# A change to a kernel

A Trainium2 kernel in Tile. Each change is traced through the code before it is run; then its result is given, and at the end why.

## The inputs

From the reference program:

~~~python
D_MODEL = 1024
BATCH = 1
SEQ = 1024
DEPTH = 1
HEAD_DIM = 64
N_Q_HEADS = 8
N_KV_HEADS = 2
Q_REP = N_Q_HEADS // N_KV_HEADS
ATTN_WIDTH = N_Q_HEADS * HEAD_DIM
KV_WIDTH = N_KV_HEADS * HEAD_DIM
WINDOW = 128
ATTN_BLOCK = 128
N_GMLP_GROUPS = 8
GMLP_WIDTH = D_MODEL - ATTN_WIDTH
GMLP_GROUP_DIM = GMLP_WIDTH // N_GMLP_GROUPS
CHUNK = 128
MIX_WIDTH = ATTN_WIDTH + GMLP_WIDTH
IN_WIDTH = ATTN_WIDTH + 2 * KV_WIDTH + 2 * GMLP_WIDTH
N_EXPERTS = 32
TOP_K = 4
D_FF = D_MODEL
SWIGLU_LIMIT = 7.0
SWIGLU_ALPHA = 1.702
MOE_BLOCK = 128
LN_EPS = 1e-5
DEEPNORM_ALPHA = (2.0 * DEPTH) ** 0.25
DEEPNORM_BETA = (8.0 * DEPTH) ** -0.25
NEG_INF = -1e30
kernel_name = "hybrid_swa_sink_gmlp_moe_deepnorm"
~~~

The reference program's inputs, by name, type and shape:

~~~text
x: float32 [1, 1024, 1024]
w_in: float32 [1, 1024, 1792]
b_in: float32 [1, 1792]
sinks: float32 [1, 8]
ln_v_g: float32 [1, 512]
ln_v_b: float32 [1, 512]
w_spatial: float32 [1, 8, 128, 128]
b_spatial: float32 [1, 8, 128]
w_out: float32 [1, 1024, 1024]
b_out: float32 [1, 1024]
ln1_g: float32 [1, 1024]
ln1_b: float32 [1, 1024]
w_router: float32 [1, 1024, 32]
b_router: float32 [1, 32]
w_gate: float32 [1, 32, 1024, 1024]
b_gate: float32 [1, 32, 1024]
w_up: float32 [1, 32, 1024, 1024]
b_up: float32 [1, 32, 1024]
w_down: float32 [1, 32, 1024, 1024]
b_down: float32 [1, 32, 1024]
ln2_g: float32 [1, 1024]
ln2_b: float32 [1, 1024]
~~~

## The kernel

This version passes the check below. Parts that the changes do not touch are left out, as marked.

~~~python
import math
from contextlib import ExitStack
import concourse.bass as bass
import concourse.tile as tile
from concourse import mybir
from concourse._compat import with_exitstack
F32 = mybir.dt.float32
F32R = mybir.dt.float32r
F16 = mybir.dt.float16
I32 = mybir.dt.int32
AF = mybir.ActivationFunctionType
OP = mybir.AluOpType
AX = mybir.AxisListType
PSUM = bass.MemoryType.PSUM
DRAM = bass.MemoryType.DRAM
S, D, NB = 1024, 1024, 8
ALPHA = 2.0 ** 0.25
EPS = 1e-5
NEG = -1e30
SENT = -3.0e38
BIG = 3.0e38
NE = 32
# ... lines 23 to 27 left out
XB, WB, RB, GB, LALD = 1, 3, 6, 4, (2, 4)
# ... lines 29 to 32 left out
class Layer:
    def __init__(self, tc, ctx, a):
        self.tc, self.nc, self.a = tc, tc.nc, a
        self.base = ctx.enter_context(tc.tile_pool(name="base", bufs=1))
        self.dram = ctx.enter_context(tc.tile_pool(name="dram", bufs=1, space=DRAM))
    def consts(self):
        nc, p, a = self.nc, self.base, self.a
        self.iden = p.tile([128, 128], F32, name="iden")
        ones = p.tile([128, 128], F32, name="ones")
        nc.gpsimd.memset(ones, 1.0)
        nc.gpsimd.affine_select(self.iden, ones, pattern=[[-1, 128]], compare_op=OP.is_equal, fill=0.0,
                                base=0, channel_multiplier=1)
        self.amask = p.tile([128, 2, 128], F32, name="amask")
        nc.gpsimd.memset(self.amask, 0.0)
        nc.gpsimd.affine_select(self.amask[:, 0], self.amask[:, 0], pattern=[[1, 128]], compare_op=OP.is_gt,
                                fill=NEG, base=0, channel_multiplier=-1)
        nc.gpsimd.affine_select(self.amask[:, 1], self.amask[:, 1], pattern=[[-1, 128]], compare_op=OP.is_ge,
                                fill=NEG, base=0, channel_multiplier=1)
# ... lines 51 to 54 left out
        self.mhalf = p.tile([128, 8], F32, name="mhalf")
# ... lines 56 to 61 left out
        nc.gpsimd.affine_select(self.below, self.ones16, pattern=[[1, 128]], compare_op=OP.is_gt, fill=0.0,
                                base=0, channel_multiplier=-1)
        self.iota1 = p.tile([128, 256], F16, name="iota1")
        nc.gpsimd.iota(self.iota1, pattern=[[1, 256]], base=1, channel_multiplier=0,
                       allow_small_or_imprecise_dtypes=True)
        self.dummy = p.tile([128, 2], F32, name="dummy")
        nc.gpsimd.iota(self.dummy[:, 0:1], pattern=[[1, 1]], base=S, channel_multiplier=1,
                       allow_small_or_imprecise_dtypes=True)
        nc.gpsimd.tensor_scalar(self.dummy[:, 1:2], self.dummy[:, 0:1], -1.0, None, op0=OP.mult)
        self.tri = p.tile([96, 32], F32, name="tri")
        self.ibd = p.tile([96, 96], F32, name="ibd")
        nc.sync.dma_start(self.ibd, a["slots"])
        for g in range(3):
            gs = slice(32 * g, 32 * g + 32)
            nc.gpsimd.affine_select(self.tri[gs], ones[gs, 0:32], pattern=[[-1, 32]], compare_op=OP.is_gt,
                                    fill=0.0, base=0, channel_multiplier=1)
        self.ecol = p.tile([32, 1], F16, name="ecol")
        nc.gpsimd.iota(self.ecol, pattern=[[1, 1]], base=0, channel_multiplier=1,
                       allow_small_or_imprecise_dtypes=True)
        self.LG = p.tile([128, NB, 36], F32, name="LG")
        nc.gpsimd.memset(self.LG, SENT)
        self.T8 = p.tile([128, NB, 8], F32, name="T8")
        nc.gpsimd.memset(self.T8, SENT)
        self.M = p.tile([128, NB, NE], F16, name="M")
        self.cum = p.tile([128, NB + 1, NE], F16, name="cum")
        nc.gpsimd.memset(self.cum[:, 0], 0.0)
        self.TS = p.tile([96, NB, 128], F16, name="TS")
        self.FH = p.tile([128, NB], F32, name="FH")
# ... lines 90 to 289 stand in the diff
            nc.vector.tensor_add(st[:, 4], st[:, 3], st[:, 2])
            nc.vector.reciprocal(st[:, 4], st[:, 4])
# ... lines 292 to 299 stand in the diff
                for z in range(2):
# ... lines 301 to 341 stand in the diff
            nc.vector.tensor_add(x[:, cs], PO.pop((b, n)), x[:, cs])
            if n == 0:
                HT[b] = pb.tile([128, 2, 6], F32, name="bn", bufs=2), pb.tile([128, 4], F32, name="mv", bufs=2)
            nc.vector.bn_stats(HT[b][0][:, n], x[:, cs])
            if n:
                self.scale1(*HT[b])
        def norm1(b):
            x = XB[b]
            st, mv = HT.pop(b)
            self.scale2(mv)
# ... lines 352 to 387 stand in the diff
            lg = self.LG[:, b, 0:NE]
            nc.vector.tensor_add(lg, p2[:, :32], brow)
            t8 = pb.tile([128, 8], F32, name="t8", bufs=2)
            nc.vector.max(t8, lg)
            gt = pb.tile([128, 44], F32, name="gt", bufs=1)
            nc.vector.tensor_scalar(gt[:, 32:33], t8[:, 0:1], -1.0, None, op0=OP.mult)
            nc.scalar.activation(gt[:, 0:32], lg, AF.Exp, bias=gt[:, 32:33])
            nc.scalar.activation(gt[:, 36:40], t8[:, 0:4], AF.Exp, bias=gt[:, 32:33], accum_out=gt[:, 33:34])
            nc.vector.tensor_copy(self.T8[:, b, 0:4], t8[:, 0:4])
            mr = pb.tile([128, 36], F32, name="mr", bufs=2)
            nc.vector.match_replace(out=mr, in_to_replace=self.T8[:, b], in_values=self.LG[:, b], imm_value=BIG)
            mk = self.M[:, b]
            nc.vector.tensor_scalar(mk, mr[:, 0:NE], 1.0e38, None, op0=OP.is_gt)
            nc.vector.tensor_add(self.cum[:, b + 1], self.cum[:, b], mk)
            TK[b] = gt
        def route4(b):
            gt, mk = TK.pop(b), self.M[:, b]
            p3 = ps.tile([128, 512], F32, name="psc", bufs=2)
            nc.tensor.matmul(p3[:, :32], self.below, mk, start=True, stop=False)
            nc.tensor.matmul(p3[:, :32], self.ones16, self.cum[:, b], start=False, stop=True)
            nc.vector.reciprocal(gt[:, 34:35], gt[:, 33:34])
            nc.vector.scalar_tensor_tensor(gt[:, 0:32], gt[:, 0:32], gt[:, 34:35], mk, op0=OP.mult, op1=OP.mult)
            sk = TK[b] = pb.tile([128, 96], F16, name="sk", bufs=2)
            nc.vector.tensor_copy(sk[:, 32:64], gt[:, 0:32])
            nc.vector.tensor_sub(gt[:, 0:32], gt[:, 0:32], sk[:, 32:64])
            nc.vector.tensor_scalar(sk[:, 64:96], gt[:, 0:32], G2S, None, op0=OP.mult)
            nc.vector.scalar_tensor_tensor(sk[:, 0:32], p3[:, :32], 1.0, mk, op0=OP.add, op1=OP.mult)
        def route5(b):
# ... lines 416 to 455 stand in the diff
        nc.gpsimd.memset(self.V[:, :, :, 1:2], 1.0)
        nc.gpsimd.iota(self.V[:, :, :, 0:1], pattern=[[128, NB], [0, NE], [0, 1]], base=0, channel_multiplier=1,
                       allow_small_or_imprecise_dtypes=True)
        self.PP = p.tile([128, NB, NE], F16, name="PP")
        w = p.tile([96, 8], F32, name="rkw")
        row = p.tile([128, NE], F32, name="crow")
        tot = p.tile([128, 3, NE], F16, name="tot")
        nc.vector.tensor_copy(tot, self.cum[:, NB:NB + 1].to_broadcast([128, 3, NE]))
        pr = ps.tile([128, 512], F32, name="pr", bufs=2)
        nc.tensor.matmul(pr[:, :NE], self.ones16, tot[:, 0], start=True, stop=True)
        nc.tensor.matmul(pr[:96, 64:65], tot.rearrange("p a e -> p (a e)"), self.ones16[:, 0:1], start=True, stop=True)
        nc.vector.tensor_copy(row, pr[:, :NE])
        nc.vector.tensor_copy(w[:, 0:1], pr[:96, 64:65])
        eq = p.tile([96, NE], F32, name="eq")
        nc.vector.scalar_tensor_tensor(eq, row[:96], w[:, 0:1], self.tri, op0=OP.is_equal, op1=OP.mult)
        nc.vector.scalar_tensor_tensor(eq, row[:96], w[:, 0:1], eq, op0=OP.is_gt, op1=OP.add,
                                       accum_out=w[:, 1:2])
        perm = p.tile([96, 96], F16, name="perm")
        nc.vector.tensor_scalar(perm, self.ibd, w[:, 1:2], None, op0=OP.is_equal)
        cnt = p.tile([32, 1], F16, name="cnt")
        nc.vector.tensor_copy(cnt, w[:32, 0:1])
        pe = ps.tile([128, 512], F32, name="pr", bufs=2)
# ... lines 478 to 488 left out
        for g in range(2):
            pv = ps.tile([128, 4, 128], F32, name="pv", bufs=2)
# ... lines 491 to 495 left out
    def moe(self):
        tc, nc, a, pm, ps = self.tc, self.nc, self.a, self.pw, self.psm
# ... lines 498 to 506 left out
        def rows_of(j):
            oh = OH.pop(j)
            pt = ps.tile([128, 512], F32, name="pt", bufs=2)
# ... lines 510 to 513 left out
        def index(j):
            for o, m in subs(j):
                t = pm.tile([128, 4], F32, name="ixf", bufs=4)
                nc.vector.tensor_copy(t[:m], PT.pop((j, o))[:m])
                ix = IDX[j, o] = pm.tile([128, 1], I32, name="ix", bufs=16)
                nc.vector.scalar_tensor_tensor(t[:m, 0:1], t[:m, 1:2], self.dummy[:m, 1:2], t[:m, 0:1],
                                               op0=OP.mult, op1=OP.add)
                nc.vector.tensor_scalar(ix[:m], t[:m, 0:1], self.dummy[:m, 0:1], None, op0=OP.add)
                gw = GW[j, o] = pm.tile([128, 1], F32, name="gw", bufs=16)
                nc.vector.scalar_tensor_tensor(gw[:m], t[:m, 3:4], 1.0 / G2S, t[:m, 2:3], op0=OP.mult, op1=OP.add)
# ... lines 524 to 528 left out
        XP = {}
        def xpose(j, o, m):
# ... lines 531 to 533 left out
            for z in range(2):
                pt = XP[j, o, z] = ps.tile([128, 8, 128], F16, name="pt", bufs=2)
# ... lines 536 to 541 left out
        pieces, at = [], {}
# ... lines 543 to 553 left out
        RAW, W, OH, PT, PG = {}, {}, {}, {}, {}
        nfl = [0]
        self.FL = self.pm.tile([128, NFL], F32, name="FL")
        def load(i):
            if not 0 <= i < len(pieces):
                return
            kind, j, hf = pieces[i]
# ... lines 561 to 568 left out
                w = RAW[i, z] = pm.tile([128, 4, 512], F32, name="raw", bufs=RB)
# ... lines 570 to 585 left out
        def bc(t, c0, nf, n):
            return t[:, c0:c0 + nf, None].to_broadcast([128, nf, n])
# ... lines 588 to 630 left out
        YP = {}
        def turn(j, o, m):
            for g in range(2):
                pt = YP[j, o, g] = ps.tile([128, 4, 128], F32, name="pt", bufs=2)
                for i in range(4):
                    nc.tensor.transpose(pt[:m, i], YT[j][:, 4 * g + i, o:o + m], self.iden)
# ... lines 637 to 698 left out
    def rescue(self):
        tc, nc, a, pm = self.tc, self.nc, self.a, self.pm
        with tc.tile_pool(name="psq", bufs=1, space=PSUM) as ps:
# ... lines 702 to 708 left out
            pt = ps.tile([128, 512], F32, name="pa", bufs=1)
# ... lines 710 to 719 left out
        with tc.If(some > 0):
            with tc.tile_pool(name="rq", bufs=1) as p, tc.tile_pool(name="psq2", bufs=1, space=PSUM) as ps:
# ... lines 722 to 742 left out
                with tc.For_i(0, NE, 1) as j:
# ... lines 744 to 747 left out
                    at = p.tile([128, 1], F32, name="at")
# ... lines 749 to 752 left out
                    nk = nc.values_load(nblk[0:1, bass.ds(j, 1)], min_val=0, max_val=NB)
# ... lines 754 to 756 left out
    def block(self, p, ps, vj, pj, at, e, bi):
# ... lines 758 to 760 left out
        nc.vector.tensor_scalar(at, at, 128.0, None, op0=OP.add)
# ... lines 762 to 764 left out
        pt = ps.tile([128, 512], F32, name="pa", bufs=1)
# ... lines 766 to 774 left out
        x = p.tile([128, D], F32, name="xr")
        nc.gpsimd.indirect_dma_start(out=x, out_offset=None, in_=self.h32,
                                     in_offset=bass.IndirectOffsetOnAxis(ap=ix, axis=0))
        def turn(src, name):
            dst = p.tile([128, NB, 128], F32, name=name)
            for g in range(2):
                pp = ps.tile([128, 4, 128], F32, name="pb", bufs=2)
                for i in range(4):
                    nc.tensor.transpose(pp[:, i], src(4 * g + i), self.iden)
                nc.vector.tensor_copy(dst[:, 4 * g:4 * g + 4], pp)
            return dst
        def product(kind, hf, rhs, name):
            w = p.tile([128, 8, 512], F32, name="w", bufs=2)
            nc.sync.dma_start(w, a["w_" + kind][bass.ds(e, 1), hf].rearrange("o p k c -> p (o k) c"))
            pp = ps.tile([128, 4, 128], F32, name=name, bufs=1)
# ... lines 790 to 793 left out
        def bc(c):
            return bi[:, c:c + 4, None].to_broadcast([128, 4, 128])
        xT = turn(lambda i: x[:, 128 * i:128 * i + 128], "xT")
        hid = p.tile([128, 8, 128], F32, name="hd")
        for hf in range(2):
            pg = product("g", hf, xT, "pg")
# ... lines 800 to 817 left out
    def final(self):
        nc, a, p = self.nc, self.a, self.pf
        x = [p.tile([128, D], F32, name=f"x{b}") for b in range(NB)]
        st = p.tile([128, NB, 2, 6], F32, name="bn")
# ... lines 822 to 830 left out
        def scale(b):
# ... lines 832 to 834 left out
            else:
                nc.vector.tensor_scalar(col(3, b), col(0, b), col(2, b), -1.0, op0=OP.mult, op1=OP.mult)
                nc.scalar.activation(x[b], x[b], AF.Identity, scale=col(2, b), bias=col(3, b))
        def mul(b):
            if b not in self.BY_DVE:
                nc.vector.tensor_mul(x[b], x[b], self.l2g)
        def add(b):
# ... lines 842 to 844 left out
        for b in range(NB):
            nc.sync.dma_start(x[b], self.acc[128 * b:128 * b + 128])
        for i in range(NB + 3):
            for f, d in ((stats, 0), (scale, 1), (mul, 2), (add, 3)):
                if 0 <= i - d < NB:
                    f(i - d)
    def scale1(self, st, mv):
        nc = self.nc
        nc.vector.bn_aggr(mv[:, 0:2], st)
        nc.vector.tensor_scalar(mv[:, 1:2], mv[:, 1:2], EPS, None, op0=OP.add)
        nc.gpsimd.tensor_tensor(mv[:, 2:3], mv[:, 1:2], self.mhalf[:, 0:1], op=OP.pow)
    def scale2(self, mv):
        self.nc.vector.tensor_scalar(mv[:, 3:4], mv[:, 0:1], mv[:, 2:3], -1.0, op0=OP.mult, op1=OP.mult)
    def run(self):
# ... lines 859 to 870 stand in the diff
                self.l2g = self.pm.tile([128, D], F32, name="l2g")
                self.l2b = self.pm.tile([128, D], F32, name="l2b")
                with tc.tile_pool(name="pw", bufs=1) as self.pw, tc.tile_pool(name="psm", bufs=1, space=PSUM) as self.psm:
                    self.moe()
                with tc.tile_pool(name="pf", bufs=1) as self.pf:
                    self.final()
                    self.rescue()
@with_exitstack
def hybrid_layer(ctx, tc, a):
    Layer(tc, ctx, a).run()
def lay(x, w_in, b_in, sinks, ln_v_g, ln_v_b, w_spatial, b_spatial, w_out, b_out, ln1_g, ln1_b, w_router, b_router, w_gate, b_gate,
        w_up, b_up, w_down, b_down, ln2_g, ln2_b):
    import numpy as np
    c = np.ascontiguousarray
# ... lines 885 to 899 stand in the diff
    d["bs_rep"] = c(np.repeat(b_spatial[0].reshape(4, 2, 128).transpose(1, 0, 2), 64, axis=0))
    rows = np.concatenate([qperm, np.arange(512, 1024)])
    d["w_o"] = c(w_out[0][rows].reshape(8, 128, 8, 128).transpose(2, 1, 0, 3))
    d["b_out"], d["ln1_g"], d["ln1_b"], d["b_router"] = c(b_out), c(ln1_g), c(ln1_b), c(b_router)
    d["w_r"] = c(w_router[0].reshape(8, 128, 32).transpose(1, 0, 2))
    for n, w in (("w_g", w_gate), ("w_u", w_up), ("w_d", w_down)):
        d[n] = c(w[0].reshape(NE, 8, 128, 2, 512).transpose(0, 3, 2, 1, 4))
    bias = np.stack([b_gate[0], b_up[0], b_down[0]], 1).reshape(NE, 24, 128)
    d["b_e"] = c(bias.transpose(0, 2, 1))
    slots = np.full((3, 32, 3, NE), -1.0, np.float32)
    for g in range(3):
        slots[g, :, g] = ORDER
    d["slots"] = slots.reshape(96, 96)
    d["ln2_g"], d["ln2_b"] = c(ln2_g), c(ln2_b)
    return d
def kernel(**inputs):
    import numpy as np
    import concourse.bacc as bacc
    from concourse.bass_utils import run_bass_kernel_spmd
    arrays = lay(**{k: np.asarray(v) for k, v in inputs.items()})
# ... lines 920 to 926 left out
~~~

## The check

Each version is built for the chip and then run in the instruction-level simulator with its race detector on. The run must end, and the outputs must be finite and agree with the reference within bounds. A version can fail by a data race, a semaphore race, a deadlock, NaN or inf, wrong values, a read of memory that it has not written, or a refusal by the build. The simulator fills memory that was never written with NaN and refuses most reads of bytes that still belong to an earlier tile. Tile gives a tile its slot at its first write; tiles of one tag take their slots in the order in which the code first writes them, while other ready work may be reordered; a deadlock over slots is found when the kernel is built.

## Change 1, to the kernel above

~~~diff
--- before.py
+++ after.py
@@ -90,200 +90,248 @@
         self.htab = self.dram.tile([S + 128, 2 * D], F16, name="htab")
         self.h32 = self.dram.tile([S + 128, D], F32, name="h32")
         self.acc = self.dram.tile([S + 128, D], F32, name="acc")
-    def load_consts_a(self):
-        nc, p, a = self.nc, self.keep, self.a
-        self.bT = p.tile([128, 9], F32, name="bT")
-        nc.gpsimd.dma_start(self.bT, a["b_t"])
-        self.sink = p.tile([128, 8], F32, name="sink")
-        nc.gpsimd.dma_start(self.sink, a["sink"].to_broadcast([128, 8]))
     def row(self, pool, name, n, eng=None):
         t = pool.tile([128, n], F32, name=name)
         (eng or self.nc.gpsimd).dma_start(t, self.a[name].to_broadcast([128, n]))
         return t
-    def phase_a(self):
+    def mixer(self):
         tc, nc, a = self.tc, self.nc, self.a
-        p = self.keep
-        pa = self.pa
-        ps = self.psa
-        self.q = p.tile([128, 4, S], F32, name="q")
-        self.kbd = p.tile([128, 2, S], F32, name="kbd")
-        self.v = p.tile([128, NB, 128], F32, name="v")
-        self.u = p.tile([128, 4, S], F32, name="u")
-        self.g = p.tile([128, NB, 512], F32, name="g")
+        keep = self.keep
+        self.q = keep.tile([128, 4, S], F32, name="q")
+        self.kbd = keep.tile([128, 2, S], F32, name="kbd")
+        self.v = keep.tile([128, NB, 128], F32, name="v")
+        self.u = keep.tile([128, 4, S], F32, name="u")
+        self.g = keep.tile([128, NB, 512], F32, name="g")
+        self.stages()
+        with ExitStack() as right:
+            def pool(n):
+                return right.enter_context(tc.tile_pool(name=n, bufs=1, side="right"))
+            self.px, self.pl, self.pwt = pool("px"), pool("pl"), pool("pwt")
+            raw = ExitStack()
+            self.prw = raw.enter_context(tc.tile_pool(name="prw", bufs=1, side="right"))
+            self.project(raw)
+        self.pb = self.left.enter_context(tc.tile_pool(name="pb", bufs=1))
+        self.blocks()
+    def project(self, raw):
+        tc, nc, a = self.tc, self.nc, self.a
+        px, pl, pwt, prw, ps = self.px, self.pl, self.pwt, self.prw, self.ps
         nc.gpsimd.memset(self.kbd[0:64, 1], 0.0)
         nc.gpsimd.memset(self.kbd[64:128, 0], 0.0)
-        zero = pa.tile([128, S], F32, name="zero")
+        ORD = ["q0", "q1", "q2", "q3", "k", "g0", "v", "g1", "u0", "u1", "u2", "u3"]
+        TCOL = {"q0": 0, "q1": 1, "q2": 2, "q3": 3, "k": 4, "v": 5, "u0": 6, "u1": 7, "u2": 8, "u3": 9}
+        seq = [(h, pc) for h in range(2) for pc in ORD]
+        RW, W, XR, xh, xl = {}, {}, {}, {}, {}
+        units = [(i, z) for i, (h, pc) in enumerate(seq) for z in range(1 if pc in TCOL else 2)]
+        def load_w(n):
+            i, z = units[n]
+            pc = seq[i][1]
+            t = RW[n] = prw.tile([128, 8, 128] if pc in TCOL else [128, 4, 256], F32, name="rw", bufs=5)
+            nc.sync.dma_start(t, a["w_t"][TCOL[pc]] if pc in TCOL else a["w_m"][int(pc[1]), z])
+        def split_w(n):
+            t = RW.pop(n)
+            s = list(t.shape)
+            wh = pwt.tile(s, F32R, name="wh", bufs=3)
+            wl = pwt.tile(s, F32R, name="wl", bufs=3)
+            m = s[1] // 2
+            for k in (slice(0, m), slice(m, 2 * m)):
+                nc.scalar.activation(wh[:, k], t[:, k], AF.Copy)
+                nc.vector.tensor_sub(wl[:, k], t[:, k], wh[:, k].bitcast(F32))
+            W.setdefault(units[n][0], []).append((wh, wl))
+        def load_x(h, k):
+            t = XR[h, k] = prw.tile([128, 2, 512], F32, name="rw", bufs=5)
+            nc.sync.dma_start(t, a["x_t"][h, :, k:k + 2])
+        def split_x(h, k):
+            r = XR[h, k & ~1][:, k & 1]
+            t = xh[h, k] = px.tile([128, 512], F32R, name="xh", bufs=10)
+            nc.scalar.activation(t, r, AF.Copy)
+            l = xl[h, k] = px.tile([128, 512], F32R, name="xl", bufs=10)
+            nc.vector.tensor_sub(l, r, t.bitcast(F32))
+        def t_mm(i):
+            h = seq[i][0]
+            (wh, wl), = W.pop(i)
+            pt = ps.tile([128, 512], F32, name="psp", bufs=2)
+            for k in range(8):
+                nc.tensor.matmul(pt, wh[:, k], xh[h, k], start=(k == 0), stop=False)
+                nc.tensor.matmul(pt, wh[:, k], xl[h, k], start=False, stop=False)
+                nc.tensor.matmul(pt, wl[:, k], xh[h, k], start=False, stop=(k == 7))
+            return pt
+        def t_out(i, pt):
+            h, pc = seq[i]
+            c = TCOL[pc]
+            hs = slice(512 * h, 512 * h + 512)
+            if pc[0] == "q":
+                nc.scalar.activation(self.q[:, c, hs], pt, AF.Identity, bias=self.bT[:, c:c + 1])
+            elif pc == "k":
+                for z in range(2):
+                    zs = slice(64 * z, 64 * z + 64)
+                    nc.vector.tensor_scalar(self.kbd[zs, z, hs], pt[zs], self.bT[zs, c:c + 1], None, op0=OP.add)
+            elif pc == "v":
+                vt = pl.tile([128, 4, 128], F32, name="vt", bufs=1)
+                nc.scalar.activation(vt.rearrange("p a b -> p (a b)"), pt, AF.Identity, bias=self.bT[:, c:c + 1])
+                def back():
+                    pv = ps.tile([128, 4, 128], F32, name="pst", bufs=2)
+                    for t in range(4):
+                        nc.tensor.transpose(pv[:, t], vt[:, t], self.iden)
+                    nc.vector.tensor_copy(self.v[:, 4 * h:4 * h + 4], pv)
+                slots.setdefault(i + 1, []).append(back)
+            else:
+                nc.scalar.activation(self.u[:, c - 6, hs], pt, AF.Gelu_apprx_tanh, bias=self.bT[:, c:c + 1])
+        def m_block(i, t, w):
+            h, pc = seq[i]
+            b, n = 4 * h + t, int(pc[1])
+            pm = ps.tile([128, 512], F32, name="psp", bufs=2)
+            ts = slice(128 * t, 128 * t + 128)
+            for k in range(8):
+                wh, wl = w[k // 4]
+                nc.tensor.matmul(pm[:, :256], xh[h, k][:, ts], wh[:, k % 4], start=(k == 0), stop=False)
+                nc.tensor.matmul(pm[:, :256], xl[h, k][:, ts], wh[:, k % 4], start=False, stop=False)
+                nc.tensor.matmul(pm[:, :256], xh[h, k][:, ts], wl[:, k % 4], start=False, stop=(k == 7))
+            g = self.g[:, b, 256 * n:256 * n + 256]
+            nc.vector.tensor_add(g, pm[:, :256], self.bvg[:, 256 * n:256 * n + 256])
+            nc.scalar.activation(g, g, AF.Gelu_apprx_tanh)
+        LN = {}
+        def bc(x):
+            return x[:, :, None].to_broadcast([128, 8, 64])
+        def ln1(b):
+            g = self.g[:, b].rearrange("p (a d) -> p a d", d=64)
+            st = pl.tile([128, 4, 8], F32, name="lnst", bufs=4)
+            sq = pl.tile([128, 8, 64], F32, name="lnsq", bufs=2)
+            LN[b] = g, st, sq
+            nc.vector.tensor_reduce(st[:, 0], g, axis=AX.X, op=OP.add)
+            nc.vector.tensor_scalar(st[:, 1], st[:, 0], 1.0 / 64, None, op0=OP.mult)
+            nc.vector.tensor_sub(g, g, bc(st[:, 1]))
+            nc.scalar.activation(sq, g, AF.Square)
+        def ln2(b):
+            g, st, sq = LN[b]
+            nc.vector.tensor_reduce(st[:, 2], sq, axis=AX.X, op=OP.add)
+            nc.vector.tensor_scalar(st[:, 2], st[:, 2], 1.0 / 64, EPS, op0=OP.mult, op1=OP.add)
+            nc.gpsimd.tensor_tensor(st[:, 3], st[:, 2], self.mhalf, op=OP.pow)
+        def ln3(b):
+            g, st, sq = LN.pop(b)
+            nc.vector.tensor_mul(g, g, bc(st[:, 3]))
+            nc.gpsimd.tensor_mul(self.g[:, b], self.g[:, b], self.lvg)
+            nc.gpsimd.tensor_add(self.g[:, b], self.g[:, b], self.lvb)
+        slots = {}
+        def later(i, f, *x):
+            slots.setdefault(i, []).append(lambda: f(*x))
+        P = len(ORD)
+        for h in range(2):
+            i0 = P * h + ORD.index("g1") + 1
+            for j in range(2):
+                for b in (4 * h + 2 * j, 4 * h + 2 * j + 1):
+                    later(i0 + j, ln1, b)
+                    later(i0 + j + 1, ln2, b)
+                    later(i0 + j + 2, ln3, b)
+            slots[i0 + 1].sort(key=lambda f: 0)
+        for f, i in ((lambda: self.softmax(0), P + 1), (lambda: self.weigh(0), P + 2), (lambda: self.gate(0), P + 4),
+                     (lambda: self.turn(0), P + 3), (lambda: self.attend_mm(0), P + 5), (lambda: self.attend_ml(0), P + 5)):
+            slots.setdefault(i, []).append(f)
+        load_w(0)
+        for k in range(0, 8, 2):
+            load_x(0, k)
+        self.small_loads(pl)
+        split_w(0)
+        for k in range(8):
+            split_x(0, k)
+        for u in (1, 2):
+            load_w(u)
+            split_w(u)
+        load_w(3)
+        load_w(4)
+        n, nu = len(seq), len(units)
+        su, lu = 3, 5
+        for i, (h, pc) in enumerate(seq):
+            if i == P - 2:
+                split_x(1, 0)
+                split_x(1, 1)
+            if pc in TCOL:
+                pt = t_mm(i)
+                t_out(i, pt)
+            else:
+                w = W.pop(i)
+                for t in range(4):
+                    m_block(i, t, w)
+            if i == P - 1:
+                for k in range(2, 8):
+                    split_x(1, k)
+            while su < nu and units[su - 3][0] <= i:
+                split_w(su)
+                su += 1
+                if lu < nu:
+                    load_w(lu)
+                    lu += 1
+                    if units[lu - 1][0] in (P - 1, P) and units[lu - 1][1] == 0:
+                        k0 = 4 * (units[lu - 1][0] - P + 1)
+                        load_x(1, k0)
+                        load_x(1, k0 + 2)
+                if su == nu:
+                    raw.close()
+                    self.start_out()
+            for f in slots.pop(i, []):
+                f()
+        for i in sorted(slots):
+            for f in slots[i]:
+                f()
+    def small_loads(self, pl):
+        nc, a, p = self.nc, self.a, self.pk
+        self.bvg = self.row(pl, "b_g", 512)
+        self.lvg = self.row(pl, "ln_vg", 512)
+        self.lvb = self.row(pl, "ln_vb", 512)
+        zero = p.tile([128, 4, 2, 256], F32, name="s", bufs=1).rearrange("p a b c -> p (a b c)")[:, :D]
         nc.gpsimd.memset(zero, 0.0)
         nc.gpsimd.dma_start(self.htab[S:], zero.bitcast(F16))
         nc.gpsimd.dma_start(self.h32[S:], zero)
         nc.gpsimd.dma_start(self.acc[S:], zero)
-        xh, xl = {}, {}
-        def load_x(h):
-            xr = pa.tile([128, 8, 512], F32, name="raw", bufs=1)
-            for k in range(0, 8, 2):
-                nc.sync.dma_start(xr[:, k:k + 2], a["x_t"][h, :, k:k + 2])
-            return xr
-        def split_x(h, xr, k):
-            t = pa.tile([128, 512], F32R, name="xh", bufs=10)
-            nc.scalar.activation(t, xr[:, k], AF.Copy)
-            xh[h, k] = t
-            l = pa.tile([128, 512], F32R, name="xl", bufs=10)
-            nc.vector.tensor_sub(l, xr[:, k], t.bitcast(F32))
-            xl[h, k] = l
-        def load_w(pc):
-            kind, c0, n = pc
-            if kind == "T":
-                w = pa.tile([128, 8, 128 * n], F32, name="rw", bufs=2)
-                for i in range(n):
-                    nc.sync.dma_start(w[:, :, 128 * i:128 * i + 128], a["w_t"][c0 + i])
-            else:
-                w = pa.tile([128, 8, 320], F32, name="rw", bufs=2)
-                nc.sync.dma_start(w, a["w_m"][c0])
-            return w
-        def split_w(pc, w):
-            n = w.shape[2]
-            wh = pa.tile([128, 8, n], F32R, name="wh", bufs=2)
-            wl = pa.tile([128, 8, n], F32R, name="wl", bufs=2)
-            for k in range(0, 8, 4):
-                nc.scalar.activation(wh[:, k:k + 4], w[:, k:k + 4], AF.Copy)
-                nc.vector.tensor_sub(wl[:, k:k + 4], w[:, k:k + 4], wh[:, k:k + 4].bitcast(F32))
-            return wh, wl
-        PIECES = [("T", 0, 2), ("T", 2, 2), ("T", 4, 1), ("M", 0, 0), ("M", 1, 0), ("T", 5, 2), ("T", 7, 2)]
-        seq = [(h, pc) for h in range(2) for pc in PIECES]
-        self.bvg = self.row(pa, "b_vg", 640)
-        self.lvg = self.row(pa, "ln_vg", 512)
-        self.lvb = self.row(pa, "ln_vb", 512)
-        raw = {0: load_w(PIECES[0])}
-        xr = {0: load_x(0)}
-        raw[1] = load_w(PIECES[1])
-        W = {0: split_w(PIECES[0], raw[0])}
-        for k in range(8):
-            split_x(0, xr[0], k)
-        def t_chunk(h, pc, i, wh, wl):
-            c = pc[1] + i
-            pt = ps.tile([128, 512], F32, name="pt", bufs=4)
-            cs = slice(128 * i, 128 * i + 128)
-            for k in range(8):
-                nc.tensor.matmul(pt, wh[:, k, cs], xh[h, k], start=(k == 0), stop=False)
-                nc.tensor.matmul(pt, wh[:, k, cs], xl[h, k], start=False, stop=False)
-                nc.tensor.matmul(pt, wl[:, k, cs], xh[h, k], start=False, stop=(k == 7))
-            hs = slice(512 * h, 512 * h + 512)
-            if c < 4:
-                nc.scalar.activation(self.q[:, c, hs], pt, AF.Identity, bias=self.bT[:, c:c + 1])
-            elif c == 4:
-                for z in range(2):
-                    zs = slice(64 * z, 64 * z + 64)
-                    nc.vector.tensor_scalar(self.kbd[zs, z, hs], pt[zs], self.bT[zs, c:c + 1], None, op0=OP.add)
-            else:
-                nc.scalar.activation(self.u[:, c - 5, hs], pt, AF.Gelu_apprx_tanh, bias=self.bT[:, c:c + 1])
-        def m_block(h, pc, t, wh, wl):
-            b = 4 * h + t
-            pm = ps.tile([128, 512], F32, name="pt", bufs=4)
-            ts = slice(128 * t, 128 * t + 128)
-            for k in range(8):
-                nc.tensor.matmul(pm[:, :320], xh[h, k][:, ts], wh[:, k], start=(k == 0), stop=False)
-                nc.tensor.matmul(pm[:, :320], xl[h, k][:, ts], wh[:, k], start=False, stop=False)
-                nc.tensor.matmul(pm[:, :320], xh[h, k][:, ts], wl[:, k], start=False, stop=(k == 7))
-            if pc[1] == 0:
-                nc.vector.tensor_add(self.v[:, b], pm[:, :128], self.bvg[:, :128])
-                nc.vector.tensor_add(self.g[:, b, :192], pm[:, 128:320], self.bvg[:, 128:320])
-            else:
-                nc.vector.tensor_add(self.g[:, b, 192:], pm[:, :320], self.bvg[:, 320:])
-                nc.scalar.activation(self.g[:, b], self.g[:, b], AF.Gelu_apprx_tanh)
-                self.ln_v(b)
-        for i, (h, pc) in enumerate(seq):
-            if i + 1 < len(seq):
-                if i + 1 == len(PIECES):
-                    split_x(1, xr[1], 0)
-                    split_x(1, xr[1], 1)
-                W[i + 1] = split_w(seq[i + 1][1], raw.pop(i + 1))
-            if i + 2 < len(seq):
-                raw[i + 2] = load_w(seq[i + 2][1])
-            if i == 1:
-                xr[1] = load_x(1)
-            wh, wl = W.pop(i)
-            if pc[0] == "T":
-                for j in range(pc[2]):
-                    t_chunk(h, pc, j, wh, wl)
-            else:
-                for t in range(4):
-                    m_block(h, pc, t, wh, wl)
-            if i + 1 == len(PIECES):
-                for k in range(2, 8):
-                    split_x(1, xr[1], k)
-    def ln_v(self, b):
-        nc, pa = self.nc, self.pa
-        g = self.g[:, b].rearrange("p (a d) -> p a d", d=64)
-        st = pa.tile([128, 4, 8], F32, name="lnst", bufs=2)
-        sq = pa.tile([128, 8, 64], F32, name="lnsq", bufs=2)
-        def bc(x):
-            return x[:, :, None].to_broadcast([128, 8, 64])
-        nc.vector.tensor_reduce(st[:, 0], g, axis=AX.X, op=OP.add)
-        nc.vector.tensor_scalar(st[:, 1], st[:, 0], 1.0 / 64, None, op0=OP.mult)
-        nc.vector.tensor_sub(g, g, bc(st[:, 1]))
-        nc.scalar.activation(sq, g, AF.Square)
-        nc.vector.tensor_reduce(st[:, 2], sq, axis=AX.X, op=OP.add)
-        nc.vector.tensor_scalar(st[:, 2], st[:, 2], 1.0 / 64, EPS, op0=OP.mult, op1=OP.add)
-        nc.gpsimd.tensor_tensor(st[:, 3], st[:, 2], self.mhalf, op=OP.pow)
-        nc.vector.tensor_mul(g, g, bc(st[:, 3]))
-        nc.gpsimd.tensor_mul(self.g[:, b], self.g[:, b], self.lvg)
-        nc.gpsimd.tensor_add(self.g[:, b], self.g[:, b], self.lvb)
-    def phase_b(self):
-        tc, nc, a = self.tc, self.nc, self.a
-        pb, ps = self.pb, self.psb
-        woh = pb.tile([128, 8, D], F32R, name="woh")
-        wol = pb.tile([128, 8, D], F32R, name="wol")
-        wsT = pb.tile([128, 8, 128], F32, name="wsT")
-        nc.gpsimd.dma_start(wsT, a["ws_t"])
+        nc.gpsimd.dma_start(self.wsT, a["ws_t"])
         for g in range(8):
-            nc.gpsimd.affine_select(wsT[:, g], wsT[:, g], pattern=[[1, 128]], compare_op=OP.is_ge, fill=0.0,
+            nc.gpsimd.affine_select(self.wsT[:, g], self.wsT[:, g], pattern=[[1, 128]], compare_op=OP.is_ge, fill=0.0,
                                     base=0, channel_multiplier=-1)
-        bs = pb.tile([128, 4, 128], F32, name="bs")
-        nc.gpsimd.dma_start(bs, a["bs_rep"])
-        bout = self.row(pb, "b_out", D)
-        l1g = self.row(pb, "ln1_g", D)
-        l1b = self.row(pb, "ln1_b", D)
-        brow = self.row(pb, "b_router", 32)
-        wr = pb.tile([128, 8, 32], F32, name="wr")
-        nc.gpsimd.dma_start(wr, a["w_r"])
-        def wo_piece(n):
-            w = pb.tile([128, 8, 128], F32, name="t4k", bufs=3)
-            nc.sync.dma_start(w, a["w_o"][n])
-            return w
-        def wo_split(n, w):
-            cs = slice(128 * n, 128 * n + 128)
-            nc.scalar.activation(woh[:, :, cs], w, AF.Copy)
-            nc.vector.tensor_sub(wol[:, :, cs], w, woh[:, :, cs].bitcast(F32))
-        P, ST, MX, XB, H = {}, {}, {}, {}, {}
-        def load_xb(b):
-            x = pb.tile([128, D], F32, name="xb", bufs=2)
-            nc.sync.dma_start(x, a["x"][b])
-            nc.scalar.mul(x, x, ALPHA)
-            nc.gpsimd.tensor_add(x, x, bout)
-            XB[b] = x
-        PT, PO, PG, MH, HT, PL, TK = {}, {}, {}, {}, {}, {}, {}
-        def scores(b):
+        nc.gpsimd.dma_start(self.bs, a["bs_rep"])
+    def stages(self):
+        nc, a, p, ps = self.nc, self.a, self.pk, self.ps
+        self.bT = p.tile([128, 10], F32, name="bT")
+        nc.gpsimd.dma_start(self.bT, a["b_t"])
+        self.sink = p.tile([128, 8], F32, name="sink")
+        nc.gpsimd.dma_start(self.sink, a["sink"].to_broadcast([128, 8]))
+        self.wsT = p.tile([128, 8, 128], F32, name="wsT")
+        self.bs = p.tile([128, 4, 128], F32, name="bs")
+        P, ST, PT, PS = {}, {}, {}, {}
+        MX = self.MX = {}
+        def blocks(b):
+            return [(0, b - 1), (1, b)] if b else [(0, b)]
+        def scores_mm(b, c):
             k0 = max(b - 1, 0) * 128
+            nk = 256 if b else 128
+            pp = PS[b, c] = ps.tile([128, 2, 256], F32, name="psc", bufs=2)
+            nc.tensor.matmul(pp[:, :, :nk], self.q[:, c, 128 * b:128 * b + 128], self.kbd[:, :, k0:k0 + nk],
+                             start=True, stop=True)
+        def scores_max(b, c):
             nk = 256 if b else 128
             m0 = self.amask if b else self.amask[:, 1:2]
             m0 = m0.rearrange("p a b -> p (a b)")
-            s = P[b] = pb.tile([128, 4, 2, 256], F32, name="s", bufs=1)
-            st = ST[b] = pb.tile([128, 5, 8], F32, name="st", bufs=2)
-            for c in range(4):
-                pp = ps.tile([128, 2, 256], F32, name="psc", bufs=2)
-                nc.tensor.matmul(pp[:, :, :nk], self.q[:, c, 128 * b:128 * b + 128], self.kbd[:, :, k0:k0 + nk],
-                                 start=True, stop=True)
-                for z in range(2):
-                    i = 2 * c + z
-                    nc.vector.tensor_tensor_reduce(out=s[:, c, z, :nk], in0=pp[:, z, :nk], in1=m0, scale=0.125,
-                                                   scalar=self.sink[:, i:i + 1], op0=OP.add, op1=OP.max,
-                                                   accum_out=st[:, 0, i:i + 1])
+            if c == 0:
+                P[b] = p.tile([128, 4, 2, 256], F32, name="s", bufs=1)
+                ST[b] = p.tile([128, 5, 8], F32, name="st", bufs=2)
+            s, st, pp = P[b], ST[b], PS.pop((b, c))
+            for z in range(2):
+                i = 2 * c + z
+                nc.vector.tensor_tensor_reduce(out=s[:, c, z, :nk], in0=pp[:, z, :nk], in1=m0, scale=0.125,
+                                               scalar=self.sink[:, i:i + 1], op0=OP.add, op1=OP.max,
+                                               accum_out=st[:, 0, i:i + 1])
+        def exps(b):
+            nk = 256 if b else 128
+            s, st = P[b], ST[b]
             nc.vector.tensor_scalar(st[:, 1], st[:, 0], -1.0, None, op0=OP.mult)
             nc.vector.tensor_add(st[:, 2], self.sink, st[:, 1])
             for i in range(8):
                 nc.scalar.activation(s[:, i // 2, i % 2, :nk], s[:, i // 2, i % 2, :nk], AF.Exp, bias=st[:, 1, i:i + 1],
                                      accum_out=st[:, 3, i:i + 1])
             nc.scalar.activation(st[:, 2], st[:, 2], AF.Exp)
+        def softmax(b):
+            for c in range(4):
+                scores_mm(b, c)
+                scores_max(b, c)
+            exps(b)
         def weigh(b):
             nk = 256 if b else 128
             s, st = P[b], ST.pop(b)
@@ -292,8 +340,6 @@
             for i in range(8):
                 nc.vector.tensor_scalar(s[:, i // 2, i % 2, :nk], s[:, i // 2, i % 2, :nk], st[:, 4, i:i + 1], None,
                                         op0=OP.mult)
-        def blocks(b):
-            return [(0, b - 1), (1, b)] if b else [(0, b)]
         def turn(b):
             s = P.pop(b)
             for i, kb in blocks(b):
@@ -301,41 +347,84 @@
                     pp = ps.tile([128, 4, 128], F32, name="pst", bufs=2)
                     for c in range(4):
                         nc.tensor.transpose(pp[:, c], s[:, c, z, 128 * i:128 * i + 128], self.iden)
-                    t = PT[b, i, z] = pb.tile([128, 4, 128], F32, name="pT", bufs=4)
+                    t = PT[b, i, z] = p.tile([128, 4, 128], F32, name="pT", bufs=4)
                     nc.scalar.copy(t, pp)
-        def attend(b):
-            mh, ml = MX[b]
-            po = ps.tile([128, 4, 128], F32, name="pso", bufs=2)
+        def mixed(b):
+            if b not in MX:
+                MX[b] = (p.tile([128, 8, 128], F32R, name="mh", bufs=2), p.tile([128, 8, 128], F32R, name="ml", bufs=2))
+            return MX[b]
+        def attend_mm(b):
+            mh, ml = mixed(b)
+            po = PS[b] = ps.tile([128, 4, 128], F32, name="pso", bufs=2)
             n = len(blocks(b))
             for i, kb in blocks(b):
                 for z in range(2):
                     nc.tensor.matmul(po[64 * z:64 * z + 64], self.v[:, kb, 64 * z:64 * z + 64], PT.pop((b, i, z)),
                                      start=(i == 0), stop=(i == n - 1))
             nc.scalar.copy(mh[:, 0:4], po)
-            nc.vector.tensor_sub(ml[:, 0:4], po, mh[:, 0:4].bitcast(F32))
+        def attend_ml(b):
+            mh, ml = MX[b]
+            nc.vector.tensor_sub(ml[:, 0:4], PS.pop(b), mh[:, 0:4].bitcast(F32))
         def gate(b):
-            mh = pb.tile([128, 8, 128], F32R, name="mh", bufs=2)
-            ml = pb.tile([128, 8, 128], F32R, name="ml", bufs=2)
-            MX[b] = mh, ml
+            mh, ml = mixed(b)
             pg = ps.tile([128, 4, 128], F32, name="pso", bufs=2)
             for i in range(4):
                 for z in range(2):
                     gr = 2 * i + z
-                    nc.tensor.matmul(pg[64 * z:64 * z + 64, i], self.g[:, b, 64 * gr:64 * gr + 64], wsT[:, gr],
+                    nc.tensor.matmul(pg[64 * z:64 * z + 64, i], self.g[:, b, 64 * gr:64 * gr + 64], self.wsT[:, gr],
                                      start=True, stop=True)
-            sg = pb.tile([128, 4, 128], F32, name="sg", bufs=1)
-            nc.vector.tensor_add(sg, pg, bs)
+            sg = p.tile([128, 4, 128], F32, name="sg", bufs=1)
+            nc.vector.tensor_add(sg, pg, self.bs)
             nc.vector.tensor_mul(sg, sg, self.u[:, :, 128 * b:128 * b + 128])
             nc.scalar.copy(mh[:, 4:8], sg)
             nc.vector.tensor_sub(ml[:, 4:8], sg, mh[:, 4:8].bitcast(F32))
+        for f in (scores_mm, scores_max, exps, softmax, weigh, turn, attend_mm, attend_ml, gate):
+            setattr(self, f.__name__, f)
+    def start_out(self):
+        tc, nc, a = self.tc, self.nc, self.a
+        pt = self.pt = self.left.enter_context(tc.tile_pool(name="pt", bufs=1))
+        XB = self.XB = {}
+        def load_xb(b):
+            XB[b] = pt.tile([128, D], F32, name="xb", bufs=2)
+            nc.sync.dma_start(XB[b], a["x"][b])
+        def wo_piece(m):
+            w = pt.tile([128, 8, 128], F32, name="t4k", bufs=3)
+            nc.sync.dma_start(w, a["w_o"][m])
+            return w
+        self.load_xb, self.wo_piece = load_xb, wo_piece
+        self.wo = [wo_piece(m) for m in range(3)]
+        load_xb(0)
+    def blocks(self):
+        nc, a = self.nc, self.a
+        pb, pt, ps = self.pb, self.pt, self.ps
+        XB, MX = self.XB, self.MX
+        woh = [pb.tile([128, 8, 512], F32R, name=f"woh{n}") for n in range(2)]
+        wol = [pb.tile([128, 8, 512], F32R, name=f"wol{n}") for n in range(2)]
+        bout = self.row(pb, "b_out", D, nc.scalar)
+        l1g = self.row(pb, "ln1_g", D)
+        l1b = self.row(pb, "ln1_b", D)
+        brow = self.row(pb, "b_router", 32)
+        wr = pb.tile([128, 8, 32], F32, name="wr")
+        nc.gpsimd.dma_start(wr, a["w_r"])
+        def wo_split(m):
+            w = self.wo[m]
+            n, cs = m // 4, slice(128 * (m % 4), 128 * (m % 4) + 128)
+            nc.scalar.activation(woh[n][:, :, cs], w, AF.Copy)
+            nc.vector.tensor_sub(wol[n][:, :, cs], w, woh[n][:, :, cs].bitcast(F32))
+            if m + 3 < 8:
+                self.wo.append(self.wo_piece(m + 3))
+        H, PO, HT, PL, TK = {}, {}, {}, {}, {}
+        def xb_mul(b):
+            nc.scalar.mul(XB[b], XB[b], ALPHA)
+        def xb_add(b):
+            nc.gpsimd.tensor_add(XB[b], XB[b], bout)
         def out_mm(b, n):
             mh, ml = MX[b]
-            cs = slice(512 * n, 512 * n + 512)
             po = PO[b, n] = ps.tile([128, 512], F32, name="psp", bufs=2)
-            for k in range(8):
-                nc.tensor.matmul(po, mh[:, k], woh[:, k, cs], start=(k == 0), stop=False)
-                nc.tensor.matmul(po, ml[:, k], woh[:, k, cs], start=False, stop=False)
-                nc.tensor.matmul(po, mh[:, k], wol[:, k, cs], start=False, stop=(k == 7))
+            for k in (4, 5, 6, 7, 0, 1, 2, 3):
+                nc.tensor.matmul(po, mh[:, k], woh[n][:, k], start=(k == 4), stop=False)
+                nc.tensor.matmul(po, ml[:, k], woh[n][:, k], start=False, stop=False)
+                nc.tensor.matmul(po, mh[:, k], wol[n][:, k], start=False, stop=(k == 3))
         def out_add(b, n):
             x = XB[b]
             cs = slice(512 * n, 512 * n + 512)
@@ -352,36 +441,39 @@
             nc.scalar.activation(x, x, AF.Identity, scale=mv[:, 2:3], bias=mv[:, 3:4])
             nc.gpsimd.tensor_mul(x, x, l1g)
         def norm2(b):
+            nc.vector.tensor_add(XB[b], XB[b], l1b)
+        def norm3(b):
             h = XB[b]
-            nc.vector.tensor_add(h, h, l1b)
-            hi = pb.tile([128, 2, D], F16, name="t4k", bufs=3)
+            hi = pt.tile([128, 2, D], F16, name="t4k", bufs=3)
             nc.scalar.activation(hi[:, 0], h, AF.Copy, scale=HS)
             nc.vector.scalar_tensor_tensor(hi[:, 1], h, HS, hi[:, 0], op0=OP.mult, op1=OP.subtract,
                                            accum_out=self.FH[:, b:b + 1])
             rows = slice(128 * b, 128 * b + 128)
             nc.sync.dma_start(self.htab[rows], hi.rearrange("p a d -> p (a d)"))
             nc.sync.dma_start(self.h32[rows], h)
-            ha = pb.tile([128, D], F32, name="t4k", bufs=3)
+            ha = pt.tile([128, D], F32, name="t4k", bufs=3)
             nc.gpsimd.tensor_scalar(ha, h, ALPHA, None, op0=OP.mult)
             nc.sync.dma_start(self.acc[rows], ha)
         def route1(b):
             h = XB.pop(b)
-            hT = H[b] = pb.tile([128, 8, 128], F32, name="t4k", bufs=3)
+            hT = H[b] = pt.tile([128, 8, 128], F32, name="t4k", bufs=3)
             for n in range(2):
-                pp = ps.tile([128, 4, 128], F32, name="pst", bufs=2)
+                pp = ps.tile([128, 4, 128], F32, name="psc", bufs=2)
                 for c in range(4):
                     k = 4 * n + c
                     nc.tensor.transpose(pp[:, c], h[:, 128 * k:128 * k + 128], self.iden)
                 nc.scalar.copy(hT[:, 4 * n:4 * n + 4], pp)
         def route2(b):
             hT = H.pop(b)
-            pl = ps.tile([128, 512], F32, name="psc", bufs=2)
+            pp = PL[b] = ps.tile([128, 512], F32, name="pst", bufs=2)
             for k in range(8):
                 gs = slice(32 * (k % 4), 32 * (k % 4) + 32)
-                nc.tensor.matmul(pl[gs, :128], wr[:, k], hT[:, k], start=(k < 4), stop=(k >= 4),
+                nc.tensor.matmul(pp[gs, :128], wr[:, k], hT[:, k], start=(k < 4), stop=(k >= 4),
                                  tile_position=(0, 32 * (k % 4)))
-            lp = PL[b] = pb.tile([128, 128], F32, name="lp", bufs=1)
-            nc.vector.tensor_copy(lp, pl[:, :128])
+        def route2b(b):
+            lp = pb.tile([128, 128], F32, name="lp", bufs=1)
+            nc.vector.tensor_copy(lp, PL[b][:, :128])
+            PL[b] = lp
         def route3(b):
             p2 = ps.tile([128, 512], F32, name="psc", bufs=2)
             nc.tensor.matmul(p2[:, :32], PL.pop(b), self.i4, start=True, stop=True)
@@ -416,40 +508,56 @@
             p4 = ps.tile([128, 1024], F16, name="psc", bufs=2)
             nc.tensor.transpose(p4[:96, :128], TK.pop(b), self.iden16)
             nc.vector.tensor_copy(self.TS[:, b], p4[:96, :128])
-        w = [wo_piece(0), wo_piece(1)]
-        load_xb(0)
-        scores(0)
-        for n in range(8):
-            wo_split(n, w[n])
-            if n + 2 < 8:
-                w.append(wo_piece(n + 2))
-        weigh(0)
-        gate(0)
-        turn(0)
-        attend(0)
-        load_xb(1)
+        s = self
+        wo_split(0)
+        wo_split(1)
+        for c in range(4):
+            s.scores_mm(1, c)
+            s.scores_max(1, c)
+            if c % 2:
+                wo_split(2 + c // 2)
+        s.exps(1)
+        xb_mul(0)
+        xb_add(0)
+        for m in range(4, 8):
+            wo_split(m)
         for b in range(NB + 2):
             def do(f, blk, *x):
                 if 0 <= blk < NB:
                     f(blk, *x)
-            do(scores, b + 1)
+            if b:
+                do(s.scores_mm, b + 1, 0)
+                do(s.scores_mm, b + 1, 1)
+                do(s.scores_max, b + 1, 0)
+                do(s.scores_max, b + 1, 1)
             do(norm1, b - 1)
+            if b:
+                do(xb_mul, b)
+                do(xb_add, b)
+                do(s.attend_ml, b)
             do(route2, b - 2)
+            if b:
+                do(s.scores_mm, b + 1, 2)
+                do(s.scores_mm, b + 1, 3)
+                do(s.scores_max, b + 1, 2)
+                do(s.scores_max, b + 1, 3)
+                do(s.exps, b + 1)
+            do(route2b, b - 2)
+            do(norm2, b - 1)
             do(out_mm, b, 0)
-            do(weigh, b + 1)
             do(out_add, b, 0)
+            do(s.weigh, b + 1)
+            do(norm3, b - 1)
             do(route3, b - 2)
-            do(gate, b + 1)
-            do(norm2, b - 1)
+            do(s.gate, b + 1)
             do(out_mm, b, 1)
-            do(turn, b + 1)
+            do(route1, b - 1)
+            do(s.turn, b + 1)
+            do(out_add, b, 1)
             do(route4, b - 2)
-            do(out_add, b, 1)
-            do(route1, b - 1)
-            do(attend, b + 1)
+            do(s.attend_mm, b + 1)
             do(route5, b - 2)
-            if b:
-                do(load_xb, b + 1)
+            do(s.load_xb, b + 1)
     def rank(self):
         nc, p, ps = self.nc, self.pm, self.psr
         self.V = p.tile([128, NB, NE, 4], F16, name="V")
@@ -859,12 +967,11 @@
         tc = self.tc
         with tc.manual_schedule():
             self.consts()
-            with tc.tile_pool(name="keep", bufs=1) as self.keep:
-                self.load_consts_a()
-                with tc.tile_pool(name="pa", bufs=1) as self.pa, tc.tile_pool(name="psa", bufs=1, space=PSUM) as self.psa:
-                    self.phase_a()
-                with tc.tile_pool(name="pb", bufs=1) as self.pb, tc.tile_pool(name="psb", bufs=1, space=PSUM) as self.psb:
-                    self.phase_b()
+            with ExitStack() as self.left:
+                self.keep = self.left.enter_context(tc.tile_pool(name="keep", bufs=1))
+                self.pk = self.left.enter_context(tc.tile_pool(name="pk", bufs=1))
+                self.ps = self.left.enter_context(tc.tile_pool(name="psx", bufs=1, space=PSUM))
+                self.mixer()
             with tc.tile_pool(name="pm", bufs=1) as self.pm:
                 with tc.tile_pool(name="psr", bufs=1, space=PSUM) as self.psr:
                     self.rank()
@@ -885,15 +992,15 @@
     x = x[0]
     w_in, b_in = w_in[0], b_in[0]
     qperm = np.concatenate([np.r_[64 * i:64 * i + 64, 64 * (4 + i):64 * (4 + i) + 64] for i in range(4)])
-    cols_t = np.concatenate([qperm, np.arange(512, 640), np.arange(768, 1280)])
-    cols_m = np.concatenate([np.arange(640, 768), np.arange(1280, 1792)])
+    cols_t = np.concatenate([qperm, np.arange(512, 1280)])
+    cols_m = np.arange(1280, 1792)
     d = {}
     d["x"] = c(x.reshape(8, 128, 1024))
     d["x_t"] = c(x.T.reshape(8, 128, 2, 512).transpose(2, 1, 0, 3))
-    d["w_t"] = c(w_in[:, cols_t].reshape(8, 128, 9, 128).transpose(2, 1, 0, 3))
-    d["w_m"] = c(w_in[:, cols_m].reshape(8, 128, 2, 320).transpose(2, 1, 0, 3))
-    d["b_t"] = c(b_in[cols_t].reshape(9, 128).T)
-    d["b_vg"] = c(b_in[cols_m][None])
+    d["w_t"] = c(w_in[:, cols_t].reshape(8, 128, 10, 128).transpose(2, 1, 0, 3))
+    d["w_m"] = c(w_in[:, cols_m].reshape(2, 4, 128, 2, 256).transpose(3, 0, 2, 1, 4))
+    d["b_t"] = c(b_in[cols_t].reshape(10, 128).T)
+    d["b_g"] = c(b_in[cols_m][None])
     d["sink"] = c(sinks[0].reshape(2, 4).T.reshape(1, 8))
     d["ln_vg"], d["ln_vb"] = c(ln_v_g), c(ln_v_b)
     d["ws_t"] = c(w_spatial[0].transpose(2, 0, 1))
~~~

### Trace

1. Diff in order.
 - `load_consts_a`, `phase_a`, `ln_v` and `phase_b` become `mixer`, `project`, `small_loads`, `stages`, `start_out` and `blocks`.
 - Projection: the `rw` ring has 5 slots, `wh`/`wl` 3 each, `xh`/`xl` 10 each; `v` is now computed transposed and turned back.
 - Attention block 0 moves into the projection. `out_mm` runs k from 4, and `woh`/`wol` are split into halves.
 - The loop in `blocks` is reordered. PSUM is one pool with tags `psp`, `pst`, `psc`, `pso`.
 - `run` opens left pools and `mixer` the right ones. `lay` changes `w_t`, `w_m`, `b_t`, `b_g`.

2. Layout. `cols_t` is qperm plus 512..1279, which is 1280 columns or 10 chunks: q in 0-3, k in 4, v (640..767) in 5, u in 6-9. `TCOL` agrees, as does `self.u[:, c - 6, hs]`. `w_m` reshapes to (z,k,p,n,c) and transposes by (3,0,2,1,4) to (n,z,p,k,c), so `a["w_m"][int(pc[1]), z]` is [128,4,256]. `wh, wl = w[k // 4]` with `wh[:, k % 4]` matches that. `b_t` is [128,10], like `self.bT`.

3. PSUM. Four tags with two slots each make 8 banks. Every tile is at most 2 KiB (`p4` is 1024 × 2 bytes). The pool closes with `self.left` before `psr` opens. This fits.

4. SBUF during projection, in bytes.
 - keep: 16384+8192+4096+16384+16384 = 61440.
 - pk: s 8192, st 320, bT and sink 96, wsT 4096, bs 2048, pT 8192, mh and ml 16384, sg 2048, making 41376.
 - px 40960; pl 6144+2048+512+4096 = 12800; pwt 24576; prw 20480.
 - These sum to 201632. The visible base tiles add about 8640, giving about 210272 against about 212,800.

 In the second phase pt (8192+12288 = 20480) and pb (about 80640) join keep and pk: 204K plus base, about 212576. Is this over? Itemised, the old keep plus old pb held the same tiles: 64 KiB of woh/wol, wsT, bs, three rows, t4k×3, xb×2, s, pT×4, mh, ml, sg and the small ones. The second phase is therefore the size of the version that fits, and the first is smaller. While pt coexists with px, pl and pwt, its 20480 replaces prw's 20480. Some base lines are left out, but they are common to both versions.

5. Weight pipeline. There are 14 units per half and `nu` is 28. Units 0-4 serve pieces 0-4; 5,6 serve 5; 7 serves 6; 8,9 serve 7; 10-13 serve 8-11. `while su < nu and units[su - 3][0] <= i` splits unit su once unit su-3 has been multiplied, so the three `wh` slots suffice. Is each unit split before use? A piece has at most two units, so for its unit n, unit n-3 belongs to an earlier piece. Piece 5 needs unit 6, which is split at i=3. This holds.

6. The `rw` ring. At the start come w0, x0, x2, x4, x6 (5 tiles). Then w1 takes w0's slot after `split_w(0)`, and w2 follows all of the `split_x` calls. Middle trip: i=5 splits 8,9 and loads 10,11; i=6 splits 10 and loads 12. i=7 splits 11 and loads 13, whose piece is 11, so `load_x(1, 0)` and `load_x(1, 2)` follow. It then splits 12, loads 14, and issues x4 and x6. Live before x6: w13, x0, x2, w14, x4, so all five slots are taken.

7. Does x6 deadlock, since its slot frees only at `split_w(13)`, coded at i=8? The waiting instruction is a DMA on `nc.sync`. Split 13 runs on ScalarE and VectorE and reads w13, which was loaded ahead of x6. Its `wh` slot needs unit 10's matmuls (piece 8), which need units split earlier. Nothing there depends on x6. Next, w15 (coded at i=8) gets w14's slot after the split at i=9, or x0's after `split_x(1, 0)` and `split_x(1, 1)` at i=10. Split 15 comes at i=10 after both. w16 takes x0's or x2's slot, and split 16 comes after `for k in range(2, 8)` at i=11. The sync queue only stalls; no cycle forms.

8. `xh`: eight tiles for h=0, with (1,0) and (1,1) in slots 9 and 10 at i=10. The other six follow `t_mm(11)`, the last reader of h=0.

9. Side slots. The g1 piece is 7, so ln1(0,1) runs at 8; ln2(0,1) then ln1(2,3) at 9; ln3(0,1) then ln2(2,3) at 10; ln3(2,3) at 11. `lnsq` has two slots and ln2 releases them before ln1(2), because the list holds ln2 first. `lnst` has four. For h=1 these run at 20-23, and n=24.
 `back` for v runs at 7 and 19; `vt` is read at 7 and rewritten at 18. `softmax(0)` is at 13, weigh 14, turn 15, gate 16, attend 17. Block 0 of g is finished at 10, u at 11, v at 7. All are written before they are read.

10. The `s` slot: `zero` is the first tile, read by three DMAs. P[0] takes the slot at 13, P[1] after `turn(0)`. All slices lie within 2048 floats, and exactly the first 1024 are memset and read. No unwritten byte is read.

11. `raw.close()` fires after unit 27 is split, at i=20 (units[24] is piece 20). Every pk tag has been used by 17, before `pt` opens. `pb` opens only after `right` has closed.

12. `blocks` at the start: `wo_split` runs 0,1,2,3, then 4-7, and each loads piece m+3, so `self.wo[m]` exists. `t4k` has three slots and each new piece follows the read of piece m. Trip b=0: weigh(1), out_mm(0,·), gate(1), turn(1), attend_mm(1), load_xb(1). The multiply and add of xb 0 ran earlier.

13. Middle trip b=3: scores 4, norm1(2), xb_mul(3), attend_ml(3), route2(1), exps(4), route2b(1), norm2(2), out(3,0), weigh(4), norm3(2), route3(1), gate(4), out(3,1), route1(2), turn(4), route4(1), attend_mm(4), route5(1), load_xb(4).
 - xb 4 takes xb 2's slot, last touched by norm3(2) and route1(2), both earlier.
 - `t4k`: hT(1) is consumed by route2(1) before hi(2), ha(2), hT(2).
 - `pso`: attend_ml(3) precedes gate(4), so at most two are open.
 - `pst`: route2's tile is drained by route2b before turn(4).
 - `psc`: two scores tiles, two maxes, twice; then each route tile is drained in turn.
 - `mh`: gate(4) takes block 2's slot, read by out_mm(2) one trip before.
 - `gt` has one slot: route3(1) then route4(1), both inside the trip.

 On the last trips, `do` skips blocks outside 0..7; b=9 runs only route2 to route5 for block 7.

14. `out_mm`: order 4,5,6,7,0..3 with `start=(k == 4)` and `stop=(k == 3)`. The PSUM page of the Trainium skill wants `first_mm` on the first matmul issued; k=4 is that one. `pg` and `po` keep their earlier per-quadrant forms.

15. Names: `stages` sets its methods by `__name__`; its inner `blocks` is not among them, so `self.blocks()` stays the method. `PS` holds both (b,c) and b keys, which do not clash. GpSimd touches no PSUM in the new lines.

16. Weighing. No fault was found. The riskiest place is the sixth `rw` tile at i=7, closed by `split_w(13)` reading w13, which was loaded ahead of x6, and needing nothing that depends on x6. The tight SBUF total is next, closed by the equal itemised sum. The forecast is a pass.

Verdict before the run: it passes the check (chance of passing: 82 in 100).

### Result

The version passed the check.

## Why change 1 passed

A near version deadlocked:

~~~text
DeadlockException: Deadlock detected!
Tile wh_414 (needed by I-416, InstActivation from kernel.py::144) is waiting for a slot of tag 'wh' (without tag= or offset=, a tile's tag is its name) of pool 'pwt' (bufs=3); all of that tag's slots are held by wh_367, wh_373, wh_408.
Tile psp_484 (needed by I-485, InstMatmult from kernel.py::193) is waiting for a slot of tag 'psp' (without tag= or offset=, a tile's tag is its name) of pool 'psx' (bufs=2); all of that tag's slots are held by psp_422, psp_457.
[cut]
~~~

From that version to this one:

~~~diff
--- before.py
+++ after.py
@@ -118,31 +118,24 @@
         nc.gpsimd.memset(self.kbd[0:64, 1], 0.0)
         nc.gpsimd.memset(self.kbd[64:128, 0], 0.0)
-        ORD = ["q0", "q1", "q2", "q3", "k", "v", "g0", "g1", "u0", "u1", "u2", "u3"]
+        ORD = ["q0", "q1", "q2", "q3", "k", "g0", "v", "g1", "u0", "u1", "u2", "u3"]
         TCOL = {"q0": 0, "q1": 1, "q2": 2, "q3": 3, "k": 4, "v": 5, "u0": 6, "u1": 7, "u2": 8, "u3": 9}
         seq = [(h, pc) for h in range(2) for pc in ORD]
         RW, W, XR, xh, xl = {}, {}, {}, {}, {}
-        def load_w(i):
+        units = [(i, z) for i, (h, pc) in enumerate(seq) for z in range(1 if pc in TCOL else 2)]
+        def load_w(n):
+            i, z = units[n]
             pc = seq[i][1]
-            if pc in TCOL:
-                t = prw.tile([128, 8, 128], F32, name="rw", bufs=5)
-                nc.sync.dma_start(t, a["w_t"][TCOL[pc]])
-                RW[i] = [t]
-            else:
-                RW[i] = []
-                for z in range(2):
-                    t = prw.tile([128, 4, 256], F32, name="rw", bufs=5)
-                    nc.sync.dma_start(t, a["w_m"][int(pc[1]), z])
-                    RW[i].append(t)
-        def split_w(i):
-            W[i] = []
-            for t in RW.pop(i):
-                s = list(t.shape)
-                wh = pwt.tile(s, F32R, name="wh", bufs=3)
-                wl = pwt.tile(s, F32R, name="wl", bufs=3)
-                m = s[1] // 2
-                for k in (slice(0, m), slice(m, 2 * m)):
-                    nc.scalar.activation(wh[:, k], t[:, k], AF.Copy)
-                    nc.vector.tensor_sub(wl[:, k], t[:, k], wh[:, k].bitcast(F32))
-                W[i].append((wh, wl))
+            t = RW[n] = prw.tile([128, 8, 128] if pc in TCOL else [128, 4, 256], F32, name="rw", bufs=5)
+            nc.sync.dma_start(t, a["w_t"][TCOL[pc]] if pc in TCOL else a["w_m"][int(pc[1]), z])
+        def split_w(n):
+            t = RW.pop(n)
+            s = list(t.shape)
+            wh = pwt.tile(s, F32R, name="wh", bufs=3)
+            wl = pwt.tile(s, F32R, name="wl", bufs=3)
+            m = s[1] // 2
+            for k in (slice(0, m), slice(m, 2 * m)):
+                nc.scalar.activation(wh[:, k], t[:, k], AF.Copy)
+                nc.vector.tensor_sub(wl[:, k], t[:, k], wh[:, k].bitcast(F32))
+            W.setdefault(units[n][0], []).append((wh, wl))
         def load_x(h, k):
             t = XR[h, k] = prw.tile([128, 2, 512], F32, name="rw", bufs=5)
@@ -237,31 +230,19 @@
         for k in range(0, 8, 2):
             load_x(0, k)
-        load_w(1)
         self.small_loads(pl)
         split_w(0)
         for k in range(8):
             split_x(0, k)
-        split_w(1)
-        load_w(2)
+        for u in (1, 2):
+            load_w(u)
+            split_w(u)
         load_w(3)
-        n = len(seq)
-        self.t4 = None
+        load_w(4)
+        n, nu = len(seq), len(units)
+        su, lu = 3, 5
         for i, (h, pc) in enumerate(seq):
-            if i + 2 < n:
-                split_w(i + 2)
-            if i + 4 < n:
-                load_w(i + 4)
-            if i == P - 4:
-                for k in range(0, 4, 2):
-                    load_x(1, k)
             if i == P - 2:
                 split_x(1, 0)
                 split_x(1, 1)
-            if i == P - 2:
-                for k in range(4, 8, 2):
-                    load_x(1, k)
-            if i == n - 2:
-                raw.close()
-                self.start_out()
             if pc in TCOL:
                 pt = t_mm(i)
@@ -274,4 +255,17 @@
                 for k in range(2, 8):
                     split_x(1, k)
+            while su < nu and units[su - 3][0] <= i:
+                split_w(su)
+                su += 1
+                if lu < nu:
+                    load_w(lu)
+                    lu += 1
+                    if units[lu - 1][0] in (P - 1, P) and units[lu - 1][1] == 0:
+                        k0 = 4 * (units[lu - 1][0] - P + 1)
+                        load_x(1, k0)
+                        load_x(1, k0 + 2)
+                if su == nu:
+                    raw.close()
+                    self.start_out()
             for f in slots.pop(i, []):
                 f()
~~~

`wh` has three slots and a g piece takes two, so splitting too far ahead could wait on slots that only later matmuls release. In this version `while su < nu and units[su - 3][0] <= i:` splits unit su only after the piece owning unit su-3 has been multiplied in code order. `ORD` also puts v between g0 and g1.

The near version had g0 and g1 adjacent and called `split_w(i + 2)` ahead of piece i's matmuls. Counting ids, `wh_367` and `wh_373` are likely g0's pair, and `wh_408` and `wh_414` g1's. `wh_414` is asked for at i=5, but g0's tiles are released only after all four m_blocks at i=6.

The second m_block, `psp_484`, needs a `psp` slot. `psp_422` (likely v) drains through a ScalarE activation coded behind I-416. `psp_457` (likely g0's first block) drains through a VectorE `tensor_add`, behind the `tensor_sub` that reads `wh_414`. That closes the cycle.

The deciding rule comes from the message, with the written order that `tc.manual_schedule()` in `run` keeps on each engine: a tile waits until a holder of its tag is released. The gate under the old `ORD`, and the new `ORD` without the gate, are not run.

On a chip. No chip run of this version is shown, and a pass in the simulator leaves that open.

The trace in hindsight. The forecast was right. Step 5 decided it: it read the `units[su - 3][0] <= i` gate and found three `wh` slots sufficient, though it did not join `wh` with `psp`. Step 16 ranked the sixth `rw` tile as riskiest; the near run broke at `wh` and `psp`.

Step 4 is false in "The visible base tiles add about 8640": the printed declarations make 7744 with 32-byte rounding. The other 896 rests on left-out lines. Its conclusion, that both versions hold the same tiles in the second phase, stands.

Step 12 has two slips that change nothing in its result. Because of `if m + 3 < 8`, only `wo_split` 0 to 4 load a further piece, and in trip b=0 `out_mm(0, 0)` and `out_add(0, 0)` are coded ahead of `weigh(1)`.

The pass settles the space doubt and the `rw` stall of steps 6 and 7 for the build and simulator.

To carry over. When a prefetch stage splits pieces into a small ring, check at the pieces needing two slots that each split is coded after the matmuls that free its slot. Also check that no PSUM drain those matmuls need is queued behind the waiting split on the same in-order engine.
